# A change to a kernel

A Trainium2 kernel in raw Bass. Each change is traced through the code before it is run; then its result is given, and at the end why.

## The inputs

From the reference program:

~~~python
D_MODEL = 1024
BATCH = 1
SEQ = 1024
DEPTH = 1
D_MIX = D_MODEL
D_CONV = D_MIX // 2
CONV_GROUPS = 8
D_GLA = D_MIX - D_CONV
GLA_HEADS = 4
HEAD_V = D_GLA // GLA_HEADS
HEAD_K = HEAD_V // 2
D_GLA_K = GLA_HEADS * HEAD_K
GATE_RANK = 16
GATE_NORMALIZER = 16.0
CHUNK = 64
D_FF = 2816
CONV_WIDTH = 3
EPS = 1e-6
SPLIT_SIZES = (D_CONV, D_CONV, D_CONV,
               D_GLA_K, D_GLA_K, D_GLA, D_GLA,
               GATE_RANK, GATE_RANK)
D_IN = sum(SPLIT_SIZES)
N_MIXERS = 2
RMS_EPS = 1e-6
MLA_HEADS = 8
QK_NOPE_DIM = 128
QK_ROPE_DIM = 64
V_HEAD_DIM = 128
Q_LORA_RANK = 384
KV_LORA_RANK = 256
ROPE_THETA = 10000.0
Q_BLOCK = 128
MLA_WIDTH = MLA_HEADS * V_HEAD_DIM
MLA_QK_DIM = QK_NOPE_DIM + QK_ROPE_DIM
MLA_IN_WIDTH = Q_LORA_RANK + KV_LORA_RANK + QK_ROPE_DIM + MLA_WIDTH
HYENA_WIDTH = D_MODEL
HYENA_ORDER = 2
SHORT_CONV = 3
POS_EMB_DIM = 33
POS_BANDS = (POS_EMB_DIM - 1) // 2
FILTER_HIDDEN = 64
N_DIRS = 2
DECAY_TARGET = 1e-2
FAST_DECAY_PCT = 0.3
def setup_inputs(seed=0):
    out = dict(first_inputs(seed))
    for name, value in second_inputs(seed + 1).items():
        if name != "x":
            out[name + "_2"] = value
    return out
def setup_inputs(seed=0):
    import zlib
    import numpy as np
    out = dict(_drawn_inputs(seed))
    spreads = {}
    factors = {'gate_bias_fwd': 4.613,
     'gate_bias_bwd': 4.299,
     'l0_norm_2': 8.0,
     'l0_q_norm_2': 8.0,
     'l0_kv_norm_2': 8.0,
     'final_norm_2': 5.9}
    for name, (base, spread) in spreads.items():
        noise = np.random.default_rng([zlib.crc32(name.encode()), seed]).standard_normal(out[name].shape)
        drawn = base * np.exp(spread * noise) if base else spread * noise
        out[name] = jnp.asarray(drawn.astype(out[name].dtype))
    for name, factor in factors.items():
        out[name] = (out[name] * factor).astype(out[name].dtype)
    return out
~~~

## The kernel

This version passes the check below. Parts that the changes do not touch are left out, as marked.

~~~python
from contextlib import ExitStack
import concourse.bass as bass
from concourse import mybir
ACT = mybir.ActivationFunctionType
ALU = mybir.AluOpType
AX = mybir.AxisListType
F32 = mybir.dt.float32
F32R = mybir.dt.float32r
U8 = mybir.dt.uint8
P = 128
T = 1024
HT = 512
D = 1024
KT = D // P
# ... lines 15 to 18 left out
CH = 64
NCH = T // CH
DMA = 16
EPS = 1e-6
MH = 8
ROPE = 64
QR, KVR = 384, 256
QT, KVT = QR // P, KVR // P
CT = QT + KVT
SOFT = (P + ROPE) ** -0.5
RING = 3
# ... lines 30 to 32 left out
U_FF = 33
U_LOOP = U_FF + 4
U_L0 = 99
U_ATT = 113
U_LAST = 125
NU = 133
C_PRE, C_POST, C_FPRE, C_FPOST, C_L0, C_FIN = (KT * n for n in range(6))
# ... lines 40 to 42 left out
C_CA = C_BIAS + HEADS
C_CF = C_CA + 12
C_LOW = C_CF + 6 * FT
NC = C_LOW + 1
def block_kernel(nc, xT, w_units, cols, w_gate, cos_t, sin_t, ident_t, mask_t, outT):
    ctx = ExitStack()
    with ctx:
        def sem(name):
            return ctx.enter_context(nc.semaphore(name))
        def sb(name, shape, dt=F32):
            return ctx.enter_context(nc.sbuf_tensor(name, shape, dt))
        def over(*tensors):
            with ExitStack() as s:
                return [s.enter_context(nc.sbuf_tensor(*t)) for t in tensors]
        mix = nc.dram_tensor("mix", (12 * P, T), F32, kind="Internal").ap()
        resid1 = nc.dram_tensor("resid1", (KT, P, T), F32, kind="Internal").ap()
        resid2 = nc.dram_tensor("resid2", (KT, P, T), F32, kind="Internal").ap()
        gates = nc.dram_tensor("gates", (MH, P, T), F32, kind="Internal").ap()
        heads = nc.dram_tensor("heads", (MH, P, T), F32, kind="Internal").ap()
        col = sb("col", [P, NC])
        idn = sb("idn", [P, P])
        ones = sb("ones", [P, P])
# ... lines 65 to 69 left out
        rstd = sb("rstd", [P, T])
        root = sb("root", [P, T])
        sq = sb("sq", [P, 2, T])
        stat = sb("stat", [P, 4, 4])
        xin, = over(("xin", [P, KT, T], F32))
        spill, sgo, gc, gb, conv, prod = over(
            ("spill", [P, 3, T], F32), ("sgo", [P, T], F32), ("gc", [P, T], F32), ("gb", [P, T], F32),
            ("conv", [P, T], F32), ("prod", [P, T + 2], F32))
        qd, kd, vt, _s, scf, scb, ty, qk1 = over(
            ("qd", [P, T], F32), ("kd", [P, T], F32), ("vt", [P, T], F32), ("pad1", [P, T], F32),
            ("scf", [P, HT], F32), ("scb", [P, HT], F32), ("ty", [P, T], F32), ("qk1", [P, 2, T], F32))
        yo, = over(("yo", [P, KT, T], F32))
        ch, gspill = over(("ch", [P, CT, T], F32R), ("gspill", [P, 3, T], F32))
        _c, qnh, qnl, qps = over(("pad2", [P, CT, T], F32), ("qnh", [P, 2, HT], F32R),
                                 ("qnl", [P, 2, HT], F32R), ("qps", [P, 2, HT], F32R))
        sb("region1", [P, 8 * T + 8])
        hh, hl = over(("hh", [P, KT, T], F32R), ("hl", [P, KT, T], F32R))
        ybh, ybl, qk0, ko, kot, vv, spv1 = over(
            ("ybh", [P, 4, T], F32R), ("ybl", [P, 4, T], F32R), ("qk0", [P, 2, T], F32), ("ko", [P, T], F32),
            ("kot", [P, T], F32), ("vv", [P, 2, T], F32), ("spv1", [P, NCH, P], F32))
# ... lines 90 to 96 stand in the diff
            ("m01", [P, T], F32), ("lr", [32, T], F32), ("wg", [32, HEADS, P], F32))
        _y, _z, spv0, sc0, dec = over(
            ("pad3", [P, 8, T], F32), ("pad4", [P, HEADS, T], F32), ("spv0", [P, NCH, P], F32),
            ("sc0", [P, T], F32), ("dec", [P, 2, NCH], F32))
        _w, xr = over(("pad5", [P, 12, T], F32), ("xr", [P, 2, T], F32))
        ah, al, cc, uu = over(("ah", [P, 4, T], F32R), ("al", [P, 4, T], F32R), ("cc", [P, 2, T], F32),
                              ("uu", [P, 2, T + 2], F32))
        kph, kpl, cost, sint, cl, cq, acc = over(
            ("kph", [P, T], F32R), ("kpl", [P, T], F32R), ("cost", [P, T], F32), ("sint", [P, T], F32),
            ("cl", [P, CT, T], F32R), ("cq", [P, CT, T], F32), ("acc", [P, T], F32))
        _a, _b, knh, knl, rope, qhi = over(
            ("pad6", [P, 4, T], F32), ("pad7", [P, CT, T], F32), ("knh", [P, 2, T], F32R),
            ("knl", [P, 2, T], F32R), ("rope", [P, 2, HT], F32), ("qhi", [P, HT], F32R))
        sb("region3", [P, 15 * T + 8])
        psum = ctx.enter_context(nc.psum_tensor("psum", [P, 8, HT], F32))
        def bank(n):
# ... lines 113 to 125 stand in the diff
        root_ready, rstd_ready, evac = sem("root_ready"), sem("rstd_ready"), sem("evac")
        go_silu, spilled = sem("go_silu"), [sem(f"spilled{j}") for j in range(3)]
        gate_done, gate_fn, la_ready, cum_ready = sem("gate_done"), sem("gate_fn"), sem("la_ready"), sem("cum_ready")
        prod_ready, conv_mid, conv_sum = sem("prod_ready"), sem("conv_mid"), sem("conv_sum")
        ya_hi, ya_lo = sem("ya_hi"), sem("ya_lo")
        q_in, k_in, v_in, g_in = sem("q_in"), sem("k_in"), sem("v_in"), sem("g_in")
        exp_qk, to_last, exp_last, prep_done = sem("exp_qk"), sem("to_last"), sem("exp_last"), sem("prep_done")
        kout_ready = sem("kout_ready")
        kt_done, vt_done, kot_ready, vv_ready = sem("kt_done"), sem("vt_done"), sem("kot_ready"), sem("vv_ready")
        kv_done, state_step, sc_done, sc_masked = sem("kv_done"), sem("state_step"), sem("sc_done"), sem("sc_masked")
        sc_ready, o_done, osq_ready, osum_done = sem("sc_ready"), sem("o_done"), sem("osq_ready"), sem("osum_done")
        oroot, o_norm, yb_hi, yb_lo = sem("oroot"), sem("o_norm"), sem("yb_hi"), sem("yb_lo")
        acc_step, sum_done = sem("acc_step"), sem("sum_done")
        xr_in, res_scaled, res_ready, res_out = [sem("xr_in0"), sem("xr_in1")], sem("res_scaled"), sem("res_ready"), sem("res_out")
        yo_zero, up_evac, tap_sum = sem("yo_zero"), sem("up_evac"), sem("tap_sum")
        act_silu, a_mul, a_hi, a_lo = sem("act_silu"), sem("a_mul"), sem("a_hi"), sem("a_lo")
        down_done, down_evac = sem("down_done"), sem("down_evac")
        rope_in, rope_part, kp_sum, kp_hi, kp_lo = sem("rope_in"), sem("rope_part"), sem("kp_sum"), sem("kp_hi"), sem("kp_lo")
        csq_ready, cacc_step, csum_done, c_root, c_rstd = sem("csq_ready"), sem("cacc_step"), sem("csum_done"), sem("c_root"), sem("c_rstd")
        c_norm, c_hi, c_lo = sem("c_norm"), sem("c_hi"), sem("c_lo")
        gate_silu, gate_out = sem("gate_silu"), [sem(f"gate_out{j}") for j in range(3)]
        piece_done, piece_hi, piece_out = sem("piece_done"), sem("piece_hi"), sem("piece_out")
        qp_part, qp_sum, qp_hi, qp_lo = sem("qp_part"), sem("qp_sum"), sem("qp_hi"), sem("qp_lo")
        s_done, s_max, s_bias, s_exp = sem("s_done"), sem("s_max"), sem("s_bias"), sem("s_exp")
        s_inv, p_ready, t_done, pt_hi, pt_lo = sem("s_inv"), sem("p_ready"), sem("t_done"), sem("pt_hi"), sem("pt_lo")
# ... lines 151 to 156 stand in the diff
            if not isinstance(v, int) or v > 0:
                eng.wait_ge(s, v)
        PIECES = (
            ((1, 0, "N1", 6), (2, 0, "R1", 7), (2, 1, "V0", 7), (3, 0, "V1", 6), (3, 1, "K0", 7), (4, 0, "V2", 6),
# ... lines 161 to 163 left out
        PAIR = len(PIECES[0]) + len(PIECES[1])
        def pieces(pair, par, step, place, last):
            base, found = pair * PAIR + (len(AHEAD) + len(PIECES[0]) * par), []
            for j, (at, where, kind, bk) in enumerate(PIECES[par]):
                if (at, where) == (step, place) and not (last and par and kind in AHEAD):
# ... lines 169 to 171 left out
        def out_of_6(pair, par, step):
            last = max(j for j, p in enumerate(PIECES[par]) if p[0] <= step and p[3] == 6)
            return pair * PAIR + (len(AHEAD) + len(PIECES[0]) * par) + last + 1
        @block.sync
        def _(sync):
            def load(u, s, reuse):
                if reuse is not None:
                    sync.wait_ge(w_split, reuse)
                sync.dma_start(wstage[:, s], w_units[u]).then_inc(w_loaded[s], DMA)
            for u in range(STG):
                load(u, u, None)
            main = (NU - STG) // STG
            with sync.Fori(0, main) as i:
                for j in range(STG):
# ... lines 186 to 191 stand in the diff
            pool.memset(epsc[:, :], EPS).then_inc(ones_set, 1)
            pool.memset(m01[:, :], 1.0).then_inc(m01_set, 1)
            pool.wait_ge(m01_set, 1)
            chunks = m01[:, :].rearrange("p (n c) -> p n c", c=CH)
# ... lines 196 to 199 left out
            def split(u, s, slot_, loaded, used):
                pool.wait_ge(w_loaded[s], loaded)
                if used is not None:
                    pool.wait_ge(unit_done, used)
                pool.tensor_tensor(wh[:, slot_], wstage[:, s], ones[:, :].unsqueeze(1).to_broadcast([P, 8, P]),
                                   ALU.mult).then_inc(w_high, 1)
                pool.wait_ge(w_high, u + 1)
                pool.tensor_tensor(wl[:, slot_], wstage[:, s], wh[:, slot_].bitcast(F32),
                                   ALU.subtract).then_inc(w_split, 1)
            for u in range(6):
                split(u, u % STG, u % RING, DMA * (u // STG + 1), u - RING + 1 if u >= RING else None)
            main = NU // 6
            with pool.Fori(1, main) as i:
                for j in range(6):
                    split(i * 6 + j, j % STG, j % RING, i * (3 * DMA) + DMA * (j // STG + 1),
# ... lines 215 to 220 stand in the diff
            def products(out, wslot, b, x, xk, start, stop):
                for n, (w, part) in enumerate(SPLIT):
                    for half in range(2):
                        t = slice(half * HT, half * HT + HT)
                        mm = pe.matmul(out[:, t], w[:, wslot, b, :], x[part][:, xk, t],
                                       start=start and n == 0, stop=stop and n == 2)
                return mm
            def unit(out, wslot, x):
# ... lines 229 to 240 stand in the diff
                for half in range(2):
                    t = slice(half * HT, half * HT + HT)
                    mm = pe.matmul(out[:, t], ones[:, :], x[:, t], start=start, stop=stop)
                return mm
# ... lines 245 to 251 stand in the diff
                    if isinstance(i, int):
                        if j == 2:
                            pe.wait_ge(evac, 1)
                    else:
                        pe.wait_ge(evac, i * 3 + (j - 1))
                    unit(slot((1 + j) % 3), (1 + j) % 3, H)
# ... lines 258 to 264 stand in the diff
                    t = slice(half * HT, half * HT + HT)
                    mm = pe.matmul(slot((13 + g) % 3)[:, t], wg[:, g, :], lr[:, t], start=True, stop=True)
                mm.then_inc(gate_done, 1)
            with pe.Fori(0, 4) as j:
                for r in range(3):
                    pe.wait_ge(w_split, j * 3 + (U_CONV + r + 1))
                    pe.wait_ge(evac, j * 3 + (15 + r))
                    unit(slot((17 + r) % 3), (U_CONV + r) % RING, H)
            def gla_scores(h):
# ... lines 274 to 277 left out
                else:
                    pe.wait_ge(evac, 29)
# ... lines 280 to 306 left out
            def gla_output(h):
# ... lines 308 to 322 left out
                sums(slot(0), sq[:, 0, :]).then_inc(osum_done, 1)
# ... lines 324 to 329 left out
            def out_unit(m, wslot, pslot):
                pe.wait_ge(w_split, m + (U_OUT + 1))
                if not isinstance(m, int):
                    pe.wait_ge(evac, m + 27)
                for k, (x, xk) in enumerate(Y):
# ... lines 335 to 339 left out
                    mm = products(slot(pslot), wslot, k, x, xk, k == 0, k == KT - 1)
                mm.then_inc(unit_done, 1)
            out_unit(0, U_OUT % RING, 1)
            out_unit(1, (U_OUT + 1) % RING, 2)
            with pe.Fori(0, 2) as i:
                for r in range(3):
# ... lines 346 to 359 stand in the diff
                pe.wait_ge(a_lo, groups * 2 + 2)
                for m in range(KT):
                    if not isinstance(groups, int) or groups or m >= 2:
                        pe.wait_ge(down_evac, groups * KT + (m - 1))
                    for kk in range(2):
                        mm = products(slot(2 + m % 2), (wslot + kk) % RING, m, (ah, al), 2 * buf + kk,
# ... lines 366 to 368 left out
                    else:
                        mm.then_inc(unit_done, 2)
            def ff_group(i, d, first):
                base = i * 12 + (U_LOOP + 6 * d)
                for j in range(4):
                    pe.wait_ge(w_split, base + (j + 1))
                    pe.wait_ge(up_evac, i * 8 + (4 * (1 + d) + j - 1))
                    unit(slot(j % 2), (U_LOOP + j) % RING, H)
                if first:
                    pe.wait_ge(root_ready, 3)
                down(base + 4, d % 2, i * 2 + d)
            ff_group(0, 0, True)
            ff_group(0, 1, False)
            with pe.Fori(1, 5) as i:
                ff_group(i, 0, False)
                ff_group(i, 1, False)
# ... lines 385 to 395 stand in the diff
                unit(slot(j % 3), j % RING, H)
            def gate_unit(m, r):
                pe.wait_ge(w_split, m + (U_L0 + 7))
                pe.wait_ge(evac, m + 41)
                unit(slot(r), r, H)
            pe.wait_ge(root_ready, 5)
            for m in range(2):
                gate_unit(m, m)
            for n in range(2):
                pe.wait_ge(cacc_step, (QT, CT)[n])
                if n:
                    pe.wait_ge(c_root, 1)
                sums(slot(3), acc[:, :]).then_inc(csum_done, 1)
# ... lines 409 to 411 left out
            pe.wait_ge(evac, 51)
            pe.wait_ge(c_lo, CT)
# ... lines 414 to 421 left out
            def piece(number, kind, bk, out_before, pair, par):
                ahead = kind in AHEAD
                u = U_ATT + (1 if kind[0] == "V" else (2, 3)[par] if ahead else 2 * par)
                pe.wait_ge(w_split, pair * 3 + (u + 1))
                wait(pe, piece_out, out_before)
                if bk == 6:
                    wait(pe, og_ready, pair * 4 + (2 * par - (1 if kind == "N1" else 0)))
                half = int(kind[1])
# ... lines 430 to 443 left out
                mm.then_inc(piece_done, 1)
            def scores(pair, par, n):
                c = pair * 16 + (8 * par + n)
                g, q = n // 4, slice(n % 4 * P, n % 4 * P + P)
                wait(pe, s_exp, c - 1)
                if n % 4 == 0:
                    wait(pe, piece_out, pair * PAIR + (len(AHEAD) + len(PIECES[0]) * par + 2 * g))
                    pe.wait_ge(qp_lo, pair * 4 + (2 * par + g + 1))
                for half in range(2):
                    t = slice(half * HT, half * HT + HT)
                    for m, (a, b) in enumerate(((qnh, knh[:, par]), (qnh, knl[:, par]), (qnl, knh[:, par]),
                                                (qps, kph), (qps, kpl))):
                        mm = pe.matmul(slot(n % 2)[:, t], a[:, g, q], b[:, t], start=m == 0, stop=m == 4)
                        if (half, m) == (0, 0) and (n == 3 or (n == 6 and par == 0)):
                            mm.then_inc(unit_done, 1)
                mm.then_inc(s_done, 1)
# ... lines 460 to 466 left out
            def weigh(pair, par, g, out_before):
                pe.wait_ge(pt_lo, pair * 16 + (8 * par + 4 * g + 4))
                pe.wait_ge(piece_out, out_before)
                wait(pe, og_ready, pair * 4 + (2 * par + g))
# ... lines 471 to 476 left out
            def head_pair(pair, first, last):
                for par in range(2):
                    for n in range(8):
                        scores(pair, par, n)
                        before = (pair, 0) if par else (pair - 1, 1)
                        for todo_piece in pieces(pair, par, n, 0, last):
# ... lines 483 to 485 left out
                        if n == 6:
                            weigh(pair, par, 0, out_of_6(pair, par, 6 if not (last and par) else 2))
# ... lines 488 to 491 left out
                        for todo_piece in pieces(pair, par, n, 1, last):
                            piece(*todo_piece, pair, par)
            for number, kind in enumerate(AHEAD):
                piece(number, kind, 7, number, -1, 1)
            head_pair(0, True, False)
# ... lines 497 to 519 stand in the diff
            act.dma_start(idn[:, :], ident_t).then_inc(const_in, DMA)
            act.dma_start(rstd[:, 0:2 * P], mask_t).then_inc(const_in, DMA)
            def high_and_square(src, gain, n, k):
                act.activation(hh[:, k, :], src, ACT.Copy, scale=col[:, gain + k:gain + k + 1]).then_inc(h_hi, 1)
                if n * KT + k >= 2:
                    act.wait_ge(sq_used, n * KT + k - 1)
# ... lines 526 to 532 stand in the diff
            act.wait_ge(sq_used, KT)
            act.wait_ge(ones_set, 1)
            take_root(root[:, :], slot(3), D, None, root_ready)
            def spills(i):
                for j in range(3):
                    act.wait_ge(evac, i * 3 + (j + 2))
# ... lines 539 to 544 left out
            act.wait_ge(rstd_ready, 1)
            for g in range(HEADS):
                z = sq[:, g % 2, :]
                act.wait_ge(evac, 14 + g)
                if g:
                    act.wait_ge(la_ready, g)
                act.activation(root[:, :], z, ACT.Abs).then_inc(gate_fn, 1)
                act.wait_ge(gate_fn, 3 * g + 1)
                act.activation(root[:, :], root[:, :], ACT.Exp, scale=-1.0).then_inc(gate_fn, 1)
                act.wait_ge(gate_fn, 3 * g + 2)
                act.activation(root[:, :], root[:, :], ACT.Ln, bias=1.0).then_inc(gate_fn, 1)
# ... lines 556 to 570 left out
            with act.Fori(0, 4) as j:
                act.wait_ge(prod_ready, j + 1)
                act.activation(conv[:, :], prod[:, 1:T + 1], ACT.Copy,
                               scale=col[:, bass.ds(j * 3 + (C_CA + 1), 1)]).then_inc(conv_mid, 1)
                act.wait_ge(conv_sum, j * 3 + 3)
                act.activation(yah[:, j, :], conv[:, :], ACT.Copy).then_inc(ya_hi, 1)
            def decay_k(h):
                act.wait_ge(cum_ready, 2 * h + 2)
                last = cum[:, h, :].rearrange("p (n c) -> p n c", c=CH)
# ... lines 580 to 582 left out
                act.activation(ko[:, :], ko[:, :], ACT.Exp, scale=1 / 16).then_inc(exp_last, 1)
            def decay_q(h):
                e1, e2 = ((qk0, qk1)[h % 2][:, n, :] for n in range(2))
                if h < 2:
                    act.wait_ge(unit_done, U_OUT)
                act.activation(e1, cum[:, h, :], ACT.Exp, scale=1 / 16)
                act.activation(e2, cum[:, h, :], ACT.Exp, scale=-1 / 16).then_inc(exp_qk, 1)
            def turned_kv(h):
# ... lines 591 to 593 left out
                act.activation(kot[:, :], slot(1), ACT.Copy).then_inc(kot_ready, 1)
# ... lines 595 to 598 left out
                act.activation(vv[:, h % 2, :], slot(1), ACT.Copy).then_inc(vv_ready, 1)
# ... lines 600 to 665 left out
            for k in range(2):
                act.dma_start(xr[:, k, :], resid1[k]).then_inc(xr_in[k], DMA)
            for m in range(KT):
# ... lines 669 to 671 left out
                act.activation(sq[:, m % 2, :], yo[:, m, :], ACT.Square).then_inc(fsq_ready, 1)
            act.wait_ge(sum_done, 2)
# ... lines 674 to 678 left out
            act.activation(kph[:, :], root[:, :], ACT.Copy).then_inc(kp_hi, 1)
            for n in range(CT):
                act.wait_ge(evac, 39 + n)
                if n >= 2:
                    act.wait_ge(cacc_step, n - 1)
                act.activation(sq[:, n % 2, :], cq[:, n, :], ACT.Square).then_inc(csq_ready, 1)
            def gate_tile(m, r):
                act.wait_ge(evac, m + 44)
# ... lines 687 to 689 left out
            for n in range(2):
# ... lines 691 to 695 left out
                for k in (range(QT), range(QT, CT))[n]:
# ... lines 697 to 699 left out
                    act.activation(ch[:, k, :], cq[:, k, :], ACT.Copy).then_inc(c_hi, 1)
# ... lines 701 to 704 left out
            def piece(number, kind, bk, out_before, pair, par):
                if kind[0] == "R":
                    g = int(kind[1])
                    act.wait_ge(qp_sum, pair * 4 + (2 * par + g + (3 if kind in AHEAD else 1)))
                    act.activation(qhi[:, :], rope[:, 0, :], ACT.Copy).then_inc(qp_hi, 1)
                    return
                act.wait_ge(piece_done, number + 1)
                half = int(kind[1])
# ... lines 713 to 718 left out
                act.activation(out, bank(bk), ACT.Copy).then_inc(piece_hi, 1)
            def normalise(pair, par, n):
                c = pair * 16 + (8 * par + n)
                act.wait_ge(s_inv, c + 1)
                act.activation(pp[:, n % 4, :], pp[:, n % 4, :], ACT.Copy,
                               scale=stat[:, n % 4, 3:4]).then_inc(p_ready, 1)
            def exponents(pair, par, n):
# ... lines 726 to 728 left out
                act.activation(pp[:, n % 4, :], slot(n % 2), ACT.Exp, bias=stat[:, n % 4, 1:2], scale=SOFT,
                               accum_out=stat[:, n % 4, 2:3]).then_inc(s_exp, 1)
            def turned(pair, par, n):
                act.wait_ge(t_done, pair * 16 + (8 * par + n + 1))
                q = slice(n % 4 * P, n % 4 * P + P)
                act.activation(pth[:, :, q], slot(2).rearrange("p (k q) -> p k q", k=TT),
                               ACT.Copy).then_inc(pt_hi, 1)
            def fetch_gate(pair, par, g):
# ... lines 737 to 742 stand in the diff
                   .then_inc(head_out[g], DMA)
            def head_pair(pair, first, last):
                for par in range(2):
                    before = (pair, 0) if par else (pair - 1, 1)
                    for n in range(8):
# ... lines 748 to 752 left out
                        for todo_piece in pieces(pair, par, n, 0, last):
# ... lines 754 to 758 left out
                        for todo_piece in pieces(pair, par, n, 1, last):
                            piece(*todo_piece, pair, par)
                        if n == 3:
                            if not (first and par == 0):
# ... lines 763 to 770 stand in the diff
            with act.Fori(1, 3) as pair:
# ... lines 772 to 805 stand in the diff
            f32 = lambda ap: ap.bitcast(F32)
            def inverse(n):
                dve.wait_ge(root_ready, n)
                dve.reciprocal(rstd[:, :], root[:, :]).then_inc(rstd_ready, 1)
                dve.wait_ge(rstd_ready, n)
            def low_of(src, gain, n, k):
                dve.wait_ge(h_hi, n * KT + k + 1)
                dve.scalar_tensor_tensor(hl[:, k, :], src, col[:, gain + k:gain + k + 1], f32(hh[:, k, :]),
                                         ALU.mult, ALU.subtract).then_inc(h_lo, 1)
            def scaled(out, src, signal):
# ... lines 816 to 822 stand in the diff
            dve.wait_ge(mask_set, 4)
            inverse(1)
            dve.wait_ge(unit_done, 1)
            scaled(lr[:, :], slot(0)[0:32, :], evac)
            dve.memset(prod[:, 0:1], 0.0)
            dve.memset(prod[:, T + 1:T + 2], 0.0).then_inc(pad_set, 1)
            def spills(i):
                for j in range(3):
                    dve.wait_ge(unit_done, i * 3 + (j + 2))
                    if not isinstance(i, int):
                        dve.wait_ge(spilled[j], i * DMA)
                    scaled(spill[:, j, :], slot((1 + j) % 3), evac)
# ... lines 835 to 838 left out
            for g in range(HEADS):
                z = sq[:, g % 2, :]
                dve.wait_ge(gate_done, g + 1)
                dve.tensor_scalar(z, slot((13 + g) % 3), col[:, C_BIAS + g:C_BIAS + g + 1], None,
                                  ALU.add).then_inc(evac, 1)
                dve.wait_ge(gate_fn, 3 * g + 3)
                dve.scalar_tensor_tensor(z, z, 0.0, root[:, :], ALU.min, ALU.subtract).then_inc(la_ready, 1)
                dve.wait_ge(la_ready, g + 1)
                dve.tensor_tensor_scan(cum[0:CH, g, :], m01[0:CH, :], z[0:CH, :], 0.0, ALU.mult,
                                       ALU.add).then_inc(cum_ready, 1)
                dve.tensor_tensor_scan(cum[CH:P, g, ::-1], m01[CH:P, ::-1], z[CH:P, ::-1], 0.0, ALU.mult,
                                       ALU.add).then_inc(cum_ready, 1)
            dve.wait_ge(pad_set, 1)
            with dve.Fori(0, 4) as j:
                tap = lambda n: col[:, bass.ds(j * 3 + (C_CA + n), 1)]
                dve.wait_ge(unit_done, j * 3 + (U_CONV + 1))
                scaled(gc[:, :], slot(2), evac)
                dve.wait_ge(unit_done, j * 3 + (U_CONV + 2))
                scaled(prod[:, 1:T + 1], slot(0), evac)
                dve.wait_ge(evac, j * 3 + 19)
                dve.tensor_tensor(prod[:, 1:T + 1], prod[:, 1:T + 1], gc[:, :], ALU.mult).then_inc(prod_ready, 1)
                dve.wait_ge(prod_ready, j + 1)
                dve.wait_ge(conv_mid, j + 1)
                dve.scalar_tensor_tensor(conv[:, :], prod[:, 0:T], tap(0), conv[:, :], ALU.mult,
                                         ALU.add).then_inc(conv_sum, 1)
                dve.wait_ge(conv_sum, j * 3 + 1)
                dve.scalar_tensor_tensor(conv[:, :], prod[:, 2:T + 2], tap(2), conv[:, :], ALU.mult,
                                         ALU.add).then_inc(conv_sum, 1)
                dve.wait_ge(unit_done, j * 3 + (U_CONV + 3))
                scaled(gb[:, :], slot(1), evac)
                dve.wait_ge(evac, j * 3 + 20)
                dve.wait_ge(conv_sum, j * 3 + 2)
                dve.tensor_tensor(conv[:, :], conv[:, :], gb[:, :], ALU.mult).then_inc(conv_sum, 1)
# ... lines 872 to 875 left out
            dve.wait_ge(unit_done, U_OUT)
# ... lines 877 to 881 left out
            def prepare_k(h):
# ... lines 883 to 892 left out
                dve.tensor_tensor(ko[:, :], kd[:, :], ko[:, :], ALU.mult).then_inc(kout_ready, 1)
# ... lines 894 to 948 left out
            def add_squares(out, src, m, signal, count):
                if m == 0:
                    dve.tensor_copy(out, src).then_inc(signal, 1)
                else:
                    dve.wait_ge(signal, count)
                    dve.tensor_tensor(out, out, src, ALU.add).then_inc(signal, 1)
# ... lines 955 to 1057 left out
            for n in range(2):
# ... lines 1059 to 1062 left out
                for k in (range(QT), range(QT, CT))[n]:
                    dve.scalar_tensor_tensor(cq[:, k, :], cq[:, k, :], col[:, C_CN + k:C_CN + k + 1],
                                             root[:, :], ALU.mult, ALU.mult).then_inc(c_norm, 1)
                    dve.wait_ge(c_hi, k + 1)
                    dve.tensor_tensor(cl[:, k, :], cq[:, k, :], f32(ch[:, k, :]), ALU.subtract).then_inc(c_lo, 1)
            for m in range(2, KT):
                gate_tile(m)
            def low(dst, src, high_, count, wait, signal):
                dve.wait_ge(wait, count)
                dve.tensor_tensor(dst, src, f32(high_), ALU.subtract).then_inc(signal, 1)
            def piece(number, kind, bk, out_before, pair, par):
                half = int(kind[1])
                if kind[0] == "R":
                    t = slice(half * HT, half * HT + HT)
                    c = pair * 4 + (2 * par + half + (3 if kind in AHEAD else 1))
                    dve.wait_ge(piece_done, number + 1)
# ... lines 1079 to 1082 left out
                    dve.scalar_tensor_tensor(qps[:, half, :], f32(qhi[:, :]), col[:, C_LOW:C_LOW + 1],
                                             rope[:, 0, :], ALU.mult, ALU.add).then_inc(qp_lo, 1)
                    return
                if kind[0] == "K":
                    part = slice(half * HT, half * HT + HT)
# ... lines 1088 to 1099 left out
            def maxima(pair, par, n):
                c = pair * 16 + (8 * par + n)
                dve.wait_ge(s_done, c + 1)
                dve.reduce_max(stat[:, n % 4, 0:1], slot(n % 2), AX.X).then_inc(s_max, 1)
                dve.wait_ge(s_max, c + 1)
                dve.tensor_scalar(stat[:, n % 4, 1:2], stat[:, n % 4, 0:1], -SOFT, None,
                                  ALU.mult).then_inc(s_bias, 1)
            def inverse_sum(pair, par, n):
                c = pair * 16 + (8 * par + n)
                dve.wait_ge(s_exp, c + 1)
                dve.reciprocal(stat[:, n % 4, 3:4], stat[:, n % 4, 2:3]).then_inc(s_inv, 1)
# ... lines 1111 to 1114 left out
            def gated(pair, par, g):
                dve.wait_ge(pv_done, pair * 4 + (2 * par + g + 1))
                dve.wait_ge(gate_in[g], pair * (2 * DMA) + DMA * (par + 1))
                wait(dve, head_out[g], pair * (2 * DMA) + DMA * par)
                t = slice(g * HT, g * HT + HT)
                dve.tensor_tensor(root[:, t], bank(6), rstd[:, t], ALU.mult).then_inc(og_ready, 1)
            def head_pair(pair, first, last):
                for par in range(2):
                    before = (pair, 0) if par else (pair - 1, 1)
                    for n in range(8):
                        maxima(pair, par, n)
                        for todo_piece in pieces(pair, par, n, 0, last):
                            piece(*todo_piece, pair, par)
                        if n == 2 and not (first and par == 0):
                            gated(*before, 1)
                        if n == 6:
                            gated(pair, par, 0)
                        if n >= 2:
                            turned(pair, par, n - 2)
                        elif not (first and par == 0):
                            turned(*before, n + 6)
# ... lines 1136 to 1141 stand in the diff
            with dve.Fori(1, 3) as pair:
# ... lines 1143 to 1164 stand in the diff
    def blocks(parts):
        return np.stack(parts, 1)
    r = lambda a, b: np.arange(a, b)
    w = inputs["w_in"][0]
    gbc, gcc, gvc, q, k, v, go, lr = 0, 512, 1024, 1536, 1792, 2048, 2560, 3072
    ranks = np.zeros((D, P), w.dtype)
# ... lines 1171 to 1249 left out
    out = nc.dram_tensor("outT", (KT, P, T), F32, kind="ExternalOutput").ap()
    block_kernel(nc, outT=out, **args)
# ... lines 1252 to 1254 left out
~~~

## The check

Each version is built for the chip and then run in the instruction-level simulator with its race detector on. The run must end, and the outputs must be finite and agree with the reference within bounds. A version can fail by a data race, a semaphore race, a deadlock, NaN or inf, wrong values, a read of memory that it has not written, or a refusal by the build. The simulator fills memory that was never written with NaN and refuses most reads of bytes that still belong to an earlier tile. The race detector takes semaphore waits and drains, with what follows from them, as order. Queue order serves between TensorE's matmuls and transposes, except in the row-tile case below; on another engine it does not order a compute instruction's write after an earlier compute instruction's read, whatever the distance. It also counts as data races, when nothing orders them, two engines on one PSUM bank and 32-partition quadrant, reads included; two matmuls from different row tiles of one tiling mode into one bank and quadrant; and two Pool instructions in which different Q7 cores both read or both write the same 16 partitions, the cores being counted from each operand's start partition. A wait on an engine's compute instruction covers its earlier compute instructions. Most reads of SBUF or PSUM bytes last written under another tensor's name are refused, padding included.

## Change 1, to the kernel above

~~~diff
--- before.py
+++ after.py
@@ -90,7 +90,7 @@
         pth, ptl, vh, vl, pp = over(
             ("pth", [P, TT, HT], F32R), ("ptl", [P, TT, HT], F32R), ("vh", [P, TT, 2 * P], F32R),
             ("vl", [P, TT, 2 * P], F32R), ("pp", [P, 4, T], F32))
-        oh, ol = over(("oh", [P, KT, T], F32R), ("ol", [P, KT, T], F32R))
+        y3, res = over(("y3", [P, KT, T], F32), ("res", [P, KT, T], F32))
         sb("region2", [P, 16 * T])
         yah, yal, cum, m01, lr, wg = over(
             ("yah", [P, 4, T], F32R), ("yal", [P, 4, T], F32R), ("cum", [P, HEADS, T], F32),
@@ -113,13 +113,19 @@
             return psum[:, n, :]
         def slot(n):
             return psum[:, 2 * n:2 * n + 2, :].rearrange("p a b -> p (a b)")
+        def head_parts(k):
+            if k < CT:
+                return ch[:, k, :], cl[:, k, :]
+            if k < CT + 2:
+                return knh[:, k - CT, :], knl[:, k - CT, :]
+            return kph[:, :], kpl[:, :]
         def chunk_kv(c):
             q = c // 2
             return bank(4 + 2 * (c % 2) + q // 4)[:, q % 4 * P:q % 4 * P + P]
         w_loaded = [sem(f"w_loaded{i}") for i in range(STG)]
         w_high, w_split = sem("w_high"), sem("w_split")
         unit_done = sem("unit_done")
-        const_in, x_in = sem("const_in"), [sem(f"x_in{k}") for k in range(KT)]
+        col_in, const_in, x_in = sem("col_in"), sem("const_in"), [sem(f"x_in{k}") for k in range(KT)]
         ones_set, m01_set, pad_set = sem("ones_set"), sem("m01_set"), sem("pad_set")
         mask_set = sem("mask_set")
         h_hi, h_lo, sq_ready, sq_used = sem("h_hi"), sem("h_lo"), sem("sq_ready"), sem("sq_used")
@@ -151,6 +157,8 @@
         pv_done, og_ready = sem("pv_done"), sem("og_ready")
         gate_in, head_out = [sem(f"gate_in{g}") for g in range(2)], [sem(f"head_out{g}") for g in range(2)]
         o_in, oh_ready, ol_ready = [sem("o_in0"), sem("o_in1")], sem("oh_ready"), sem("ol_ready")
+        res_in, half_done, y_scaled = [sem(f"res_in{m}") for m in range(KT)], sem("half_done"), sem("y_scaled")
+        fin_half, out_half = sem("fin_half"), sem("out_half")
         fsq_ready, facc_step, fin_ready, out_done = sem("fsq_ready"), sem("facc_step"), sem("fin_ready"), sem("out_done")
         block = ctx.enter_context(nc.Block())
         def wait(eng, s, v):
@@ -186,6 +194,10 @@
                     load(i * STG + STG + j, j, i * STG + 1 + j)
             for u in range(STG + main * STG, NU):
                 load(u, u % STG, u - STG + 1)
+            for k in range(KT):
+                sync.wait_ge(fin_half, k + 1)
+                sync.dma_start(outT[k, :, 0:HT], y3[:, k, 0:HT]).then_inc(out_half, DMA)
+            sync.wait_ge(out_half, KT * DMA)
         @block.gpsimd
         def _(pool):
             pool.memset(ones[:, :], 1.0)
@@ -215,6 +227,10 @@
                           i * 6 + (j - RING + 1))
             for u in range(6 * main, NU):
                 split(u, u % STG, u % RING, DMA * (u // STG + 1), u - RING + 1)
+            pool.wait_ge(rstd_ready, 6)
+            for k in range(KT):
+                pool.wait_ge(y_scaled, k + 1)
+                pool.tensor_tensor(y3[:, k, 0:HT], y3[:, k, 0:HT], rstd[:, 0:HT], ALU.mult).then_inc(fin_half, 1)
         @block.tensor
         def _(pe):
             SPLIT = ((wh, 0), (wh, 1), (wl, 0))
@@ -229,12 +245,13 @@
                 for k in range(KT):
                     mm = products(out, wslot, k, x, k, k == 0, k == KT - 1)
                 mm.then_inc(unit_done, 1)
-            def first_unit(wslot, n):
+            def first_units(wslots, n):
                 for k in range(KT):
                     pe.wait_ge(h_lo, n * KT + k + 1)
-                    mm = products(slot(0), wslot, k, (hh, hl), k, k == 0, k == KT - 1)
-                    if k == KT - 1:
-                        mm.then_inc(unit_done, 1)
+                    for j, wslot in enumerate(wslots):
+                        mm = products(slot(j), wslot, k, (hh, hl), k, k == 0, k == KT - 1)
+                        if k == KT - 1:
+                            mm.then_inc(unit_done, 1)
                     pe.wait_ge(sq_ready, n * KT + k + 1)
                     sums(slot(3), sq[:, k % 2, :], k == 0, k == KT - 1).then_inc(sq_used, 1)
             def sums(out, x, start=True, stop=True):
@@ -245,7 +262,7 @@
             H = (hh, hl)
             pe.wait_ge(ones_set, 1)
             pe.wait_ge(w_split, 1)
-            first_unit(0, 0)
+            first_units((0,), 0)
             def spilled_units(i):
                 for j in range(3):
                     pe.wait_ge(w_split, i * 3 + (j + 2))
@@ -258,7 +275,7 @@
             spilled_units(0)
             with pe.Fori(1, 4) as i:
                 spilled_units(i)
-            pe.wait_ge(const_in, 4 * DMA)
+            pe.wait_ge(const_in, 3 * DMA)
             for g in range(HEADS):
                 pe.wait_ge(evac, 11 + g)
                 for half in range(2):
@@ -346,14 +363,13 @@
                     out_unit(i * 3 + (2 + r), (U_OUT + 2 + r) % RING, r)
             pe.wait_ge(acc_step, 8)
             sums(slot(3), root[:, :]).then_inc(sum_done, 1)
-            pe.wait_ge(w_split, U_FF + 1)
+            pe.wait_ge(w_split, U_FF + 2)
             pe.wait_ge(evac, 37)
             pe.wait_ge(root_ready, 2)
-            first_unit(U_FF % RING, 1)
-            for j in range(1, 4):
+            first_units((U_FF % RING, (U_FF + 1) % RING), 1)
+            for j in range(2, 4):
                 pe.wait_ge(w_split, U_FF + j + 1)
-                if j >= 2:
-                    pe.wait_ge(up_evac, j - 1)
+                pe.wait_ge(up_evac, j - 1)
                 unit(slot(j % 2), (U_FF + j) % RING, H)
             def down(base, buf, groups, wslot=(U_LOOP + 4) % RING):
                 pe.wait_ge(w_split, base + 2)
@@ -385,11 +401,11 @@
             down(U_LOOP + 60, 0, 10, (U_LOOP + 60) % RING)
             pe.wait_ge(acc_step, 16)
             sums(slot(3), root[:, :]).then_inc(sum_done, 1)
-            pe.wait_ge(w_split, U_L0 + 1)
+            pe.wait_ge(w_split, U_L0 + 2)
             pe.wait_ge(up_evac, 44)
             pe.wait_ge(root_ready, 4)
-            first_unit(0, 2)
-            for j in range(1, 6):
+            first_units((0, 1), 2)
+            for j in range(2, 6):
                 pe.wait_ge(w_split, U_L0 + j + 1)
                 if j >= 3:
                     pe.wait_ge(evac, 37 + j - 2)
@@ -497,23 +513,55 @@
             with pe.Fori(1, 3) as pair:
                 head_pair(pair, False, False)
             head_pair(3, False, True)
+            def last_products(m, k, halves=(0, 1)):
+                for n in range(3):
+                    w, part = SPLIT[n]
+                    for half in halves:
+                        t = slice(half * HT, half * HT + HT)
+                        mm = pe.matmul(slot(m % 3)[:, t], w[:, (U_LAST + m) % RING, k, :], head_parts(k)[part][:, t],
+                                       start=k == 0 and n == 0, stop=k == KT - 1 and n == 2)
+                return mm
+            def first_heads(m, ks):
+                pe.wait_ge(w_split, U_LAST + m + 1)
+                for k in ks:
+                    pe.wait_ge(ol_ready, k + 1)
+                    mm = last_products(m, k)
+                if ks[-1] == KT - 1:
+                    mm.then_inc(unit_done, 1)
+            pe.wait_ge(s_exp, 8 * MH - 1)
+            first_heads(0, range(CT))
             turn(3, 1, 6)
+            pe.wait_ge(s_exp, 8 * MH)
+            first_heads(1, range(CT))
             turn(3, 1, 7)
+            first_heads(0, [CT])
+            first_heads(1, [CT])
             weigh(3, 1, 1, out_of_6(3, 1, 2))
-            for m in range(KT):
+            first_heads(0, [CT + 1])
+            first_heads(1, [CT + 1])
+            pe.wait_ge(ol_ready, KT + 1)
+            first_heads(0, [CT + 2])
+            first_heads(1, [CT + 2])
+            for m in range(2, KT - 1):
                 pe.wait_ge(w_split, U_LAST + m + 1)
                 if m >= 3:
                     pe.wait_ge(evac, 51 + m - 2)
                 for k in range(KT):
-                    if m == 0:
-                        pe.wait_ge(ol_ready, k + 1)
-                    mm = products(slot(m % 3), (U_LAST + m) % RING, k, (oh, ol), k, k == 0, k == KT - 1)
+                    mm = last_products(m, k)
                 mm.then_inc(unit_done, 1)
-            pe.wait_ge(facc_step, KT)
-            sums(slot(3), root[:, :]).then_inc(sum_done, 1)
+            pe.wait_ge(w_split, NU)
+            pe.wait_ge(evac, 51 + KT - 3)
+            for half in range(2):
+                for k in range(KT):
+                    mm = last_products(KT - 1, k, (half,))
+                mm.then_inc(half_done, 1)
+            for half in range(2):
+                t = slice(half * HT, half * HT + HT)
+                pe.wait_ge(facc_step, KT + half)
+                pe.matmul(slot(3)[:, t], ones[:, :], root[:, t], start=True, stop=True).then_inc(sum_done, 1)
         @block.scalar
         def _(act):
-            act.dma_start(col[:, :], cols).then_inc(const_in, DMA)
+            act.dma_start(col[:, :], cols).then_inc(col_in, DMA)
             for k in range(KT):
                 act.dma_start(xin[:, k, :], xT[k]).then_inc(x_in[k], DMA)
             act.dma_start(wg[:, :, :], w_gate).then_inc(const_in, DMA)
@@ -526,7 +574,7 @@
                 act.activation(sq[:, k % 2, :], src, ACT.Square).then_inc(sq_ready, 1)
             def take_root(out, src, count, done, signal):
                 act.activation(out, src, ACT.Sqrt, bias=epsc[:, :], scale=1.0 / count).then_inc(signal, 1)
-            act.wait_ge(const_in, 4 * DMA)
+            act.wait_ge(col_in, DMA)
             for k in range(KT):
                 act.wait_ge(x_in[k], DMA)
                 high_and_square(xin[:, k, :], C_PRE, 0, k)
@@ -737,6 +785,16 @@
                 wait(act, og_ready, pair * 4 + (2 * par + g - 1))
                 act.dma_start(rstd[:, g * HT:g * HT + HT], gates[pair * 2 + par, :, g * HT:g * HT + HT])\
                    .then_inc(gate_in[g], DMA)
+            def load_head(k):
+                if k >= 2:
+                    act.wait_ge(ol_ready, k - 1)
+                if k == 6:
+                    for s in head_out:
+                        act.wait_ge(s, (MH - 1) * DMA)
+                act.dma_start(sq[:, k % 2, :], heads[k]).then_inc(o_in[k % 2], DMA)
+            def head_high(k):
+                act.wait_ge(o_in[k % 2], DMA * (k // 2 + 1))
+                act.activation(head_parts(k)[0], sq[:, k % 2, :], ACT.Copy).then_inc(oh_ready, 1)
             def store_head(pair, par, g):
                 act.wait_ge(og_ready, pair * 4 + (2 * par + g + 1))
                 act.dma_start(heads[pair * 2 + par, :, g * HT:g * HT + HT], root[:, g * HT:g * HT + HT])\
@@ -763,8 +821,20 @@
                                 store_head(*before, 1)
                             fetch_gate(pair, par, 0)
                         if n == 7:
-                            store_head(pair, par, 0)
+                            if not (last and par):
+                                store_head(pair, par, 0)
                             fetch_gate(pair, par, 1)
+                        if last and (par, n) == (0, 6):
+                            for s in head_out:
+                                act.wait_ge(s, (MH - 2) * DMA)
+                            load_head(0)
+                            load_head(1)
+                        if last and par and n >= 3:
+                            if n == 3:
+                                act.wait_ge(piece_done, 4 * PAIR)
+                            if n >= 4:
+                                load_head(n - 2)
+                            head_high(n - 3)
             for number, kind in enumerate(AHEAD):
                 piece(number, kind, 7, number, -1, 1)
             head_pair(0, True, False)
@@ -772,34 +842,39 @@
                 head_pair(pair, False, False)
             head_pair(3, False, True)
             normalise(3, 1, 7)
+            load_head(6)
             turned(3, 1, 6)
+            act.wait_ge(s_done, 8 * MH)
+            head_high(5)
             turned(3, 1, 7)
-            store_head(3, 1, 1)
-            for s in head_out:
-                act.wait_ge(s, MH * DMA)
-            for k in range(2):
-                act.dma_start(xr[:, k, :], resid2[k]).then_inc(xr_in[k], DMA)
-            for k in range(2):
-                act.dma_start(sq[:, k, :], heads[k]).then_inc(o_in[k], DMA)
+            head_high(6)
+            for g in range(2):
+                t = slice(g * HT, g * HT + HT)
+                act.wait_ge(og_ready, 2 * MH - 1 + g)
+                act.activation(head_parts(7)[0][:, t], root[:, t], ACT.Copy).then_inc(oh_ready, 1)
             act.wait_ge(pv_done, 2 * MH)
-            for k in range(KT):
-                act.wait_ge(o_in[k % 2], DMA * (k // 2 + 1))
-                act.activation(oh[:, k, :], sq[:, k % 2, :], ACT.Copy).then_inc(oh_ready, 1)
-                act.wait_ge(ol_ready, k + 1)
-                if k + 2 < KT:
-                    act.dma_start(sq[:, k % 2, :], heads[k + 2]).then_inc(o_in[k % 2], DMA)
             for m in range(KT):
+                act.dma_start(res[:, m, :], resid2[m]).then_inc(res_in[m], DMA)
+            for m in range(KT + 1):
+                half = m - (KT - 1)
+                t = slice(half * HT, half * HT + HT) if half >= 0 else slice(0, T)
+                k = min(m, KT - 1)
                 act.wait_ge(evac, 52 + m)
-                if m + 2 < KT:
-                    act.dma_start(xr[:, m % 2, :], resid2[m + 2]).then_inc(xr_in[m % 2], DMA)
                 if m >= 2:
-                    act.wait_ge(facc_step, m - 1)
-                act.activation(sq[:, m % 2, :], yo[:, m, :], ACT.Square).then_inc(fsq_ready, 1)
-            act.wait_ge(sum_done, 3)
-            take_root(root[:, :], slot(3), D, None, root_ready)
+                    act.wait_ge(facc_step, m - 1 if half < 1 else KT - 2)
+                act.activation(sq[:, k % 2, t], y3[:, k, t], ACT.Square).then_inc(fsq_ready, 1)
+                if half < 0:
+                    act.activation(y3[:, k, :], y3[:, k, :], ACT.Copy,
+                                   scale=col[:, C_FIN + k:C_FIN + k + 1]).then_inc(y_scaled, 1)
+            for half in range(2):
+                t = slice(half * HT, half * HT + HT)
+                act.wait_ge(sum_done, 3 + half)
+                take_root(root[:, t], slot(3)[:, t], D, None, root_ready)
+                act.activation(y3[:, KT - 1, t], y3[:, KT - 1, t], ACT.Copy,
+                               scale=col[:, C_FIN + KT - 1:C_FIN + KT]).then_inc(y_scaled, 1)
             for k in range(KT):
                 act.wait_ge(fin_ready, k + 1)
-                act.dma_start(outT[k], yo[:, k, :]).then_inc(out_done, DMA)
+                act.dma_start(outT[k, :, HT:T], y3[:, k, HT:T]).then_inc(out_done, DMA)
             act.wait_ge(out_done, KT * DMA)
         @block.vector
         def _(dve):
@@ -816,7 +891,7 @@
                 dve.tensor_tensor(out, src, rstd[0:out.shape[0], :], ALU.mult).then_inc(signal, 1)
             for k in range(KT):
                 low_of(xin[:, k, :], C_PRE, 0, k)
-            dve.wait_ge(const_in, 4 * DMA)
+            dve.wait_ge(const_in, 3 * DMA)
             for n in range(4):
                 dve.tensor_copy(mask[:, :, n * P:(n + 1) * P],
                                 rstd[:, 0:2 * P].rearrange("p (a b) -> p a b", a=2)).then_inc(mask_set, 1)
@@ -1136,6 +1211,10 @@
                         for todo_piece in pieces(pair, par, n, 1, last):
                             piece(*todo_piece, pair, par)
                         inverse_sum(pair, par, n)
+                        if last and par and n >= 3:
+                            head_low(n - 3)
+            def head_low(k):
+                low(head_parts(k)[1], sq[:, k % 2, :], head_parts(k)[0], k + 1, oh_ready, ol_ready)
             for number, kind in enumerate(AHEAD):
                 piece(number, kind, 7, number, -1, 1)
             head_pair(0, True, False)
@@ -1143,22 +1222,35 @@
                 head_pair(pair, False, False)
             head_pair(3, False, True)
             turned(3, 1, 6)
+            head_low(5)
             turned(3, 1, 7)
-            gated(3, 1, 1)
+            head_low(6)
+            for g in range(2):
+                if g:
+                    gated(3, 1, 1)
+                t = slice(g * HT, g * HT + HT)
+                low(head_parts(7)[1][:, t], root[:, t], head_parts(7)[0][:, t], MH + g, oh_ready, ol_ready)
+            for m in range(KT - 1):
+                dve.wait_ge(unit_done, U_LAST + m + 1)
+                dve.wait_ge(res_in[m], DMA)
+                dve.tensor_tensor(y3[:, m, :], slot(m % 3), res[:, m, :], ALU.add).then_inc(evac, 1)
+                dve.wait_ge(fsq_ready, KT + m + 1)
+                add_squares(root[:, :], sq[:, m % 2, :], m, facc_step, m)
+            dve.wait_ge(res_in[KT - 1], DMA)
+            for half in range(2):
+                t = slice(half * HT, half * HT + HT)
+                dve.wait_ge(half_done, half + 1)
+                dve.tensor_tensor(y3[:, KT - 1, t], slot((KT - 1) % 3)[:, t], res[:, KT - 1, t],
+                                  ALU.add).then_inc(evac, 1)
+                dve.wait_ge(fsq_ready, 2 * KT + half)
+                dve.wait_ge(facc_step, KT - 1)
+                dve.tensor_tensor(root[:, t], root[:, t], sq[:, (KT - 1) % 2, t], ALU.add).then_inc(facc_step, 1)
+                dve.wait_ge(root_ready, 6 + half)
+                dve.reciprocal(rstd[:, t], root[:, t]).then_inc(rstd_ready, 1)
+            dve.wait_ge(rstd_ready, 7)
             for k in range(KT):
-                low(ol[:, k, :], sq[:, k % 2, :], oh[:, k, :], k + 1, oh_ready, ol_ready)
-            for m in range(KT + 1):
-                if m < KT:
-                    dve.wait_ge(unit_done, U_LAST + m + 1)
-                    dve.wait_ge(xr_in[m % 2], DMA * (8 + m // 2 + 1))
-                    dve.tensor_tensor(yo[:, m, :], slot(m % 3), xr[:, m % 2, :], ALU.add).then_inc(evac, 1)
-                if m:
-                    dve.wait_ge(fsq_ready, KT + m)
-                    add_squares(root[:, :], sq[:, (m - 1) % 2, :], m - 1, facc_step, m - 1)
-            inverse(6)
-            for k in range(KT):
-                dve.scalar_tensor_tensor(yo[:, k, :], yo[:, k, :], col[:, C_FIN + k:C_FIN + k + 1], rstd[:, :],
-                                         ALU.mult, ALU.mult).then_inc(fin_ready, 1)
+                dve.wait_ge(y_scaled, k + 1 if k < KT - 1 else KT + 1)
+                dve.tensor_tensor(y3[:, k, HT:T], y3[:, k, HT:T], rstd[:, HT:T], ALU.mult).then_inc(fin_ready, 1)
 def _units(np, inputs):
     def up(w, cols):
         return w[:, cols].reshape(KT, P, P).transpose(1, 0, 2)
~~~

### Trace

**1. Diff walk.**
- Region2: `oh, ol` become `y3` (0..8T) and `res` (8T..16T).
- `head_parts`: k 0..4 in `ch`/`cl`, 5..6 in `knh`/`knl`, 7 in `kph`/`kpl`.
- New semaphores: `col_in`, `res_in`, `half_done`, `y_scaled`, `fin_half`, `out_half`. `const_in` totals 3 DMAs.
- SP stores the first half of each output row. Pool multiplies those halves by `rstd`.
- `first_units` interleaves two weight units into slots 0 and 1 at norms 2 and 3.
- PE tail: `last_products`, `first_heads` around turns 6 and 7, and tile 7 in halves.
- ACT: `load_head`, `head_high` in the last head pair and behind it; head 7 comes from `root`; the residual goes to `res`; each tile is squared, then scaled in place.
- DVE: `head_low`, per-tile sums, then a two-half final loop.

**2. Constants.** `col` signals `col_in`; `wg`, `idn` and the mask signal `const_in`, three times 16. PE and DVE wait for `3 * DMA`, the full total, and ACT waits for `col_in` before using gains. These counts agree.

**3. First units.** For n=1 the weight slots are 33%3=0 and 34%3=1, and the outputs are banks 0..1 and 2..3, with sums in 6..7. PE waits for `w_split` 35. Slot 1 must be free: `evac` 37 precedes it. The two accumulation groups sit in different banks, so neither `first_mm` clears the other's bits (the Trainium skill, PSUM). Then j=2 waits `up_evac` 1 for slot 0 and j=3 waits 2 for slot 1. For n=2, j=2 uses slot 2 and j=3 waits `evac` 38, tile 0. Both hold.

**4. Head storage.** Does writing `ch[0]` overtake a projection read? ACT runs `wait_ge(piece_done, 4 * PAIR)` at (par 1, n=3) before `head_high(0)`. The number base gives 4*PAIR pieces, if every skipped one is in AHEAD. The step list of `PIECES[1]` is left out, so whether all are issued by step 3 is not visible. `cl[0]` follows through `oh_ready` 1. `head_high(5)` comes after `s_done` 64, which frees `knh`, `knl`, `kph` and `kpl` together.

**5. Head loads.** At (3,0,6) each `head_out` has six stores, so 96 is complete. Head 6 needs 112: g0 is stored at (3,0,7), g1 at about (3,1,3), both before `load_head(6)`. `load_head(2)` waits `ol_ready` 1, which DVE raises after `oh_ready` 1; `load_head(6)` waits 5, raised by `head_low(4)`. Both `sq` halves alternate correctly. Head 7 is not stored and is read from `root`: half 0 after `og_ready` 15, half 1 after 16. DVE takes low half 0, runs `gated(3,1,1)`, then takes half 1, so this does not block.

**6. PE tail.** `first_heads(0, range(5))` writes slot 0 after `s_exp` 63, the last even tile. Slot 1 waits for 64. Turns use slot 2 and `weigh` uses bank 6, so open groups keep their own banks. m=3 waits `evac` 52 and m=6 waits 55. Tile 7 uses slot 1 and waits 56, which covers tile 4. All slot reuse is ordered.

**7. Region2 reuse.** `res` overwrites `vh`, `vl` and `pp` after ACT waits `pv_done` 16, PE's last reader. `y3` overwrites `pth`/`ptl` only after `unit_done` 126, later in PE order than the last weigh. All bytes of both new names are written before reading.

**8. ACT scaling, tiles 0..6.** For m=0 ACT waits `evac` 52 and issues `act.activation(sq[:, k % 2, t], y3[:, k, t], ACT.Square).then_inc(fsq_ready, 1)`. The next instruction is `act.activation(y3[:, k, :], y3[:, k, :], ACT.Copy, ...)`. Square reads y3[0]; Copy writes those same bytes. Is anything between them? The `facc_step` wait stands before Square and applies only from m=2; no `fsq_ready` wait is on ACT. The check states that, outside TensorE, queue order does not order a write after an earlier read. The pair is unordered at every m from 0 to 6. The kernel guards the same shape elsewhere: DVE copies the mask out of `rstd`, then runs `dve.wait_ge(mask_set, 4)` before `inverse(1)` overwrites `rstd`. Here no such wait exists, so this is likely a data race on `y3`.

**9. Tile 7's scaling.** Its Copy comes after `sum_done` 3 or 4. That follows `facc_step`, which follows `fsq_ready` from the Square. Only the first seven tiles are exposed.

**10. Final halves.** `evac` enters at 51: the last gate tile waits for m+44 = 51. Tiles 0..6 bring it to 58. DVE half 0 raises 59, waits `fsq_ready` 16, raises `facc_step` 8 and then executes `dve.wait_ge(root_ready, 6 + half)` with value 6. `root_ready` is 5 until ACT's `take_root` for half 0. ACT reaches that only after its loop `for m in range(KT + 1)`, whose trip m=8 runs `act.wait_ge(evac, 52 + m)`, value 60. Only DVE half 1 raises 60, and it stands behind the `root_ready` 6 wait. PE can raise `sum_done` 3, but ACT is not there to use it. DVE waits for ACT and ACT waits for DVE: a deadlock on every schedule.

**11. Output path.** Pool would wait `rstd_ready` 6 and then `y_scaled` 1..8; DVE waits up to 9 for tile 7. Those counts match what ACT would raise. Pool handles the first half and DVE the second, so they are disjoint. SP sends only after `fin_half`. Nothing here precedes the two findings.

**12. Weighing.** Two faults stand out. The race on `y3[:, 0, :]` is met at the first residual tile, when ACT issues Copy behind Square. The cycle over `evac` 60 and `root_ready` 6 closes seven tiles later. With the detector on, the forecast is a data race reported first; if it reported only at the end of a run, the deadlock would be seen instead.

Verdict before the run: it fails with a data race (chance of passing: 2 in 100).

### Result

The version deadlocked.

~~~text
DeadlockException: Deadlock detected!
simulate(): machine quiescent with 11 timeline(s) still parked — deadlock:
  Core 0: DVE waits for ACT, ACT waits for DVE.
  The program has branches, so an instruction said to be still to come may never run.
  Core 0: DVE is stuck at I-9352 (Reciprocal, kernel.py:1249): root_ready (Sem123) is 5 and must be >= 6. ACT I-7319 (Activation, kernel.py:576) would add 1, but comes 3 instructions after I-7316, where ACT is stuck; 1 more instruction would add to it.
  Core 0: ACT is stuck at I-7316 (EventSemaphore, just before kernel.py:865): evac (Sem125) is 59 and must be >= 60. DVE I-9354 (TensorTensor, kernel.py:1243) would add 1, but comes 1 instruction after I-9352, where DVE is stuck.
  Core 0: PL is stuck at I-206 (EventSemaphore, just before kernel.py:233): rstd_ready (Sem124) is 5 and must be >= 6. DVE I-9352 (Reciprocal, kernel.py:1249) would add 1, but DVE is stuck at it; 1 more instruction would add to it.
  Core 0: PE is stuck at I-6088 (Matmult, kernel.py:561): facc_step (Sem236) is 8 and must be >= 9. DVE I-9357 (TensorTensor, kernel.py:1247) would add 1, but comes 3 instructions after I-9352, where DVE is stuck.
  Core 0: SP is stuck at I-84 (DMACopy, kernel.py:199): fin_half (Sem233) is 0 and must be >= 1. PL I-207 (TensorTensor, kernel.py:233) would add 1, but comes 1 instruction after I-206, where PL is 
~~~

## Trying a fix

Step 10 found this: root_ready 5 against 6 stops DVE, evac 59 against 60 stops ACT. The repair moves both reciprocals behind both tile-7 additions. Step 8's unordered Square and Copy on y3 also get a fsq_ready wait.

~~~diff
--- before.py
+++ after.py
@@ -865,4 +865,5 @@
                 act.activation(sq[:, k % 2, t], y3[:, k, t], ACT.Square).then_inc(fsq_ready, 1)
                 if half < 0:
+                    act.wait_ge(fsq_ready, KT + m + 1)
                     act.activation(y3[:, k, :], y3[:, k, :], ACT.Copy,
                                    scale=col[:, C_FIN + k:C_FIN + k + 1]).then_inc(y_scaled, 1)
@@ -1246,4 +1247,6 @@
                 dve.wait_ge(facc_step, KT - 1)
                 dve.tensor_tensor(root[:, t], root[:, t], sq[:, (KT - 1) % 2, t], ALU.add).then_inc(facc_step, 1)
+            for half in range(2):
+                t = slice(half * HT, half * HT + HT)
                 dve.wait_ge(root_ready, 6 + half)
                 dve.reciprocal(rstd[:, t], root[:, t]).then_inc(rstd_ready, 1)
~~~

DVE now raises evac 60 and facc_step 9 before it needs root_ready 6, so ACT can leave its square loop and PE can form both sums. The added wait reads 9 to 15 for tiles 0 to 6, each raised by the Square just issued, so it cannot block. The remaining risk is a race that the deadlock hid, for instance around the early writes into ch or the head loads into sq, which rest partly on left-out lines. Chance of passing: 84 in 100.

The patched version passed the check.

The pass confirms that the cycle is gone; the patched version was not run on a chip. It does not prove the added `fsq_ready` wait necessary. The order gives up an overlap. Half 0's root already stood behind half 1's residual addition in change 1, because ACT's `m=8` trip comes before `take_root`; the patch leaves that as it is and now puts half 0's reciprocal behind both of half 1's additions as well. Moving ACT's m=8 trip behind half 0's `take_root`, with DVE's loop left as in change 1, would also break the cycle and keep that overlap.

## Why change 1 failed

A wait whose only increment stands behind a wait for what the waiter raises only after its own wait never ends. The rule follows from in-order queues and the printed counts. Before the change each output tile was added and squared whole, and the one `inverse(6)` came after all additions, so DVE had given ACT everything before it asked for a root. A chip would hang too: the Trainium skill, Debugging Trainium Hangs, lists unsatisfiable semaphore waits as a cause.

The trace in hindsight. Step 10 traced the real cycle with the right values. The forecast failed on the ranking in step 12, which put the race of step 8 first. Step 8 rested on the stated rule on a write after an earlier read, plus one guarded example (`mask_set`). The failing run stopped after ACT had passed all seven of those pairs and reported no race.

The patched version puts a wait between `ACT.Square` and the in-place `ACT.Copy`, so its pass does not tell whether the unguarded pair would have been reported. The failing run reported no race on it, and the printed runs say nothing of the chip on it.

Before the run, step 12 could have weighed the two by their grounds: the cycle follows from printed counts on every schedule, while the race rested on the check's rule alone, with no printed message that shows how the detector reports an in-place pair or whether it does so before a deadlock ends the run. Being met earlier decides between faults equally established.

To carry over. When a final pass is split into halves, run each engine's loop by hand and check that no engine waits for half 1's input before it gives what its partner needs to leave half 0. Rank a cycle proved by counts above a suspected same-engine race in an in-place pair like Square and Copy here, where both read exactly the same bytes and the later one overwrites them.
